# A change to a kernel

A Trainium2 kernel in Tile for eight cores. Each change is traced through the code before it is run; then its result is given, and at the end why.

## The inputs

From the reference program:

~~~python
D_MODEL = 2048
BATCH = 1
SEQ = 256
DEPTH = 2
N_A_LAYERS = DEPTH // 2
N_B_LAYERS = DEPTH - N_A_LAYERS
GDN_HEADS = 16
GDN_DK = 128
GDN_DV = 128
GDN_QK_WIDTH = GDN_HEADS * GDN_DK
GDN_V_WIDTH = GDN_HEADS * GDN_DV
GDN_CONV_CH = 2 * GDN_QK_WIDTH + GDN_V_WIDTH
GDN_PROJ = GDN_CONV_CH + GDN_V_WIDTH + 2 * GDN_HEADS
CONV_WIDTH = 4
CHUNK = 64
GDN_EPS = 1e-6
DIFF_HEADS = 16
DIFF_DK = D_MODEL // DIFF_HEADS // 2
DIFF_DV = 2 * DIFF_DK
DIFF_Q_WIDTH = 2 * DIFF_HEADS * DIFF_DK
DIFF_V_WIDTH = DIFF_HEADS * DIFF_DV
Q_BLOCK = 128
SUBLN_EPS = 1e-5
D_FF = 4 * D_MODEL
ALPHA = (2 * DEPTH) ** 0.25
BETA = (8 * DEPTH) ** -0.25
LN_EPS = 1e-5
kernel_name = "yoco_gdn_diffattn_hybrid"
_drawn_inputs = setup_float32
def setup_float32(seed: int = 0) -> dict:
    key = jax.random.key(0)
    ks = jax.random.split(key, 16)
    nrm = lambda k, shape, scale: jax.random.normal(k, shape, jnp.float32) * scale
    x = nrm(ks[0], (BATCH, SEQ, D_MODEL), 1.0)
    gdn_w_in = nrm(ks[1], (N_A_LAYERS, D_MODEL, GDN_PROJ), D_MODEL ** -0.5)
    gdn_conv_w = nrm(ks[2], (N_A_LAYERS, CONV_WIDTH, GDN_CONV_CH), CONV_WIDTH ** -0.5)
    gdn_a_log = jnp.log(jax.random.uniform(ks[3], (N_A_LAYERS, GDN_HEADS), jnp.float32, 1.0, 16.0))
    dt = jnp.exp(jax.random.uniform(ks[4], (N_A_LAYERS, GDN_HEADS), jnp.float32, math.log(1e-3), math.log(1e-1)))
    gdn_dt_bias = dt + jnp.log(-jnp.expm1(-dt))
    gdn_norm_w = 1.0 + nrm(ks[5], (N_A_LAYERS, GDN_DV), 0.02)
    gdn_w_out = nrm(ks[6], (N_A_LAYERS, GDN_V_WIDTH, D_MODEL), GDN_V_WIDTH ** -0.5 * BETA)
    diff_w_q = nrm(ks[7], (N_B_LAYERS, D_MODEL, DIFF_Q_WIDTH), D_MODEL ** -0.5)
    diff_lambda = nrm(ks[8], (N_B_LAYERS, 4, DIFF_DK), 0.1)
    diff_subln_w = 1.0 + nrm(ks[9], (N_B_LAYERS, DIFF_DV), 0.02)
    diff_w_o = nrm(ks[10], (N_B_LAYERS, DIFF_V_WIDTH, D_MODEL), DIFF_V_WIDTH ** -0.5 * BETA)
    shared_w_kv = nrm(ks[11], (D_MODEL, DIFF_Q_WIDTH + DIFF_V_WIDTH), D_MODEL ** -0.5)
    mlp_w_up = nrm(ks[12], (DEPTH, D_MODEL, D_FF), D_MODEL ** -0.5)
    mlp_w_down = nrm(ks[13], (DEPTH, D_FF, D_MODEL), D_FF ** -0.5 * BETA)
    ln_g = 1.0 + nrm(ks[14], (DEPTH, 2, D_MODEL), 0.02)
    ln_b = nrm(ks[15], (DEPTH, 2, D_MODEL), 0.02)
    return {"x": x, "gdn_w_in": gdn_w_in, "gdn_conv_w": gdn_conv_w, "gdn_a_log": gdn_a_log,
            "gdn_dt_bias": gdn_dt_bias, "gdn_norm_w": gdn_norm_w, "gdn_w_out": gdn_w_out,
            "diff_w_q": diff_w_q, "diff_lambda": diff_lambda, "diff_subln_w": diff_subln_w,
            "diff_w_o": diff_w_o, "shared_w_kv": shared_w_kv, "mlp_w_up": mlp_w_up,
            "mlp_w_down": mlp_w_down, "ln_g": ln_g, "ln_b": ln_b}
def setup_float32(seed=0):
    import zlib
    import numpy as np
    out = dict(_drawn_inputs(seed))
    spreads = {}
    factors = {'gdn_norm_w': 8.0, 'diff_subln_w': 21.499}
    for name, (base, spread) in spreads.items():
        noise = np.random.default_rng([zlib.crc32(name.encode()), seed]).standard_normal(out[name].shape)
        drawn = base * np.exp(spread * noise) if base else spread * noise
        out[name] = __import__('jax').numpy.asarray(drawn.astype(out[name].dtype))
    for name, factor in factors.items():
        out[name] = (out[name] * factor).astype(out[name].dtype)
    return out
def setup_inputs():
    return {k: jnp.asarray(v).astype(jnp.bfloat16) for k, v in setup_float32(0).items()}
~~~

## The kernel

This version passes the check below. Parts that the changes do not touch are left out, as marked.

~~~python
import math
import ml_dtypes
import numpy as np
import concourse.bass as bass
from concourse import mybir
BF = mybir.dt.bfloat16
F32 = mybir.dt.float32
ACT = mybir.ActivationFunctionType
ALU = mybir.AluOpType
AX = mybir.AxisListType
P = 128
KT = 16
ALPHA = 4.0 ** 0.25
LN_EPS = 1e-5
GDN_EPS = 1e-6
SUBLN_EPS = 1e-5
LAMBDA_INIT = 0.8 - 0.6 * math.exp(-0.3)
ALL = ("core_a", "core_b", "hbm")
GROUPS = [list(range(8))]
def input_shard_spec():
    return {
        "gdn_w_out": (None, None, ALL),
        "diff_w_q": (None, None, ALL),
        "diff_w_o": (None, None, ALL),
        "mlp_w_up": (None, None, ALL),
        "mlp_w_down": (None, ALL, None),
        "ln_g": (None, None, ALL),
        "ln_b": (None, None, ALL),
        "gdn_a_log": (None, ALL),
        "gdn_dt_bias": (None, ALL),
    }
def _constants():
# ... lines 33 to 38 left out
    triu = (i[:, None] <= i[None, :]).astype(np.float32)
    ident = np.eye(P, dtype=np.float32)
    neg = np.where(i[None, :] <= i[:, None], 0.0, -1e30).astype(np.float32)
    bf = np.concatenate([lv.reshape(P, 7 * P), triu, ident, neg], axis=1).astype(ml_dtypes.bfloat16)
    f32 = np.concatenate([triu, ident], axis=1).astype(np.float32)
    return bf, f32
def kernel(tc, ins, outs):
# ... lines 46 to 49 left out
    cf_d = nc.inline_tensor(cf_np, name="cf_table")
    from contextlib import ExitStack
    ET = mybir.EngineType
    SYNC = mybir.DependencyInfo(mybir.DependencyClass.Sync, mybir.DependencyReason.DATA)
    with ExitStack() as st:
# ... lines 55 to 60 left out
        gp = gst.enter_context(tc.sbuf_pool(name="gdn", bufs=1))
        def mm_tile(dt=F32, cols=512):
            return pmm.tile([P, cols], dt, name="mm")
        def sm_tile(dt=F32, cols=512):
            return psm.tile([P, cols], dt, name="sm")
        hist = []
        def load(eng, o, i, keep=8):
            ins_ = eng.dma_start(out=o, in_=i)
            if keep and len(hist) >= keep:
                tc.add_manual_dep(ins_.ins, hist[-keep].ins.name, SYNC, reason="bounded prefetch")
            hist.append(ins_)
        ones_f = const.tile([P, P], F32, name="ones_f")
        nc.vector.memset(ones_f[:], 1.0)
        warm = const.tile([P, 1], F32, name="warm")
        nc.scalar.activation(warm[:], ones_f[:, 0:1], ACT.Softplus)
        cbf = const.tile([P, 10 * P], BF, name="cbf")
        identt = const.tile([P, P], BF, name="identt")
        nc.scalar.dma_start(out=identt[:], in_=cbf_d[:, 8 * P:9 * P])
        ident = identt[:]
        pidv = nc.scalar.partition_id()
        xinb = wpool.tile([P, 4096], BF, name="w")
        xin = [xinb[:, h * 2048:(h + 1) * 2048] for h in range(2)]
        for h in range(2):
            for q in range(2):
                load(nc.sync, xin[h][:, q * 1024:(q + 1) * 1024], ins["x"][0, h * P:(h + 1) * P, q * 1024:(q + 1) * 1024])
        pid_sp = nc.sync.partition_id()
        cwn = const.tile([4, 3, 256], BF, name="cwn")
        nc.sync.dma_start(
            out=cwn[:],
            in_=ins["gdn_conv_w"][0].rearrange("j (s c) -> j s c", s=3)[:, :, bass.ds(pid_sp * 256, 256)])
        w_in = ins["gdn_w_in"][0]
        pidd = nc.vector.partition_id()
        cf = const.tile([P, 2 * P], F32, name="cf")
        nc.gpsimd.dma_start(out=cf[:], in_=cf_d[:, :])
        alog = const.tile([P, 2], BF, name="alog")
        dtb = const.tile([P, 2], BF, name="dtb")
        nc.gpsimd.dma_start(out=alog[:], in_=ins["gdn_a_log"][0, :].partition_broadcast(P))
        nc.gpsimd.dma_start(out=dtb[:], in_=ins["gdn_dt_bias"][0, :].partition_broadcast(P))
        nw = const.tile([P, P], BF, name="nw")
        sw = const.tile([P, P], BF, name="sw")
        lp = const.tile([P, 4, 64], BF, name="lp")
        lnn = const.tile([8, 256], BF, name="lnn")
        def late_loads():
            nc.gpsimd.dma_start(out=nw[:], in_=ins["gdn_norm_w"][0, :].partition_broadcast(P))
            nc.gpsimd.dma_start(out=sw[:], in_=ins["diff_subln_w"][0, :].partition_broadcast(P))
            nc.gpsimd.dma_start(
                out=lp[:].rearrange("p a b -> p (a b)"),
                in_=ins["diff_lambda"][0].rearrange("a b -> (a b)").partition_broadcast(P))
            nc.gpsimd.dma_start(out=lnn[0:4, :], in_=ins["ln_g"].rearrange("l s c -> (l s) c"))
            nc.gpsimd.dma_start(out=lnn[4:8, :], in_=ins["ln_b"].rearrange("l s c -> (l s) c"))
        lvmask = cbf[:, 0:7 * P].rearrange("p (l c) -> p l c", l=7)
        triu_b = cbf[:, 7 * P:8 * P]
# ... lines 113 to 115 left out
        onesD = const.tile([P, 1], BF, name="onesD")
        nc.vector.memset(onesD[:], 1.0 / 2048.0)
        nhalf = const.tile([P, 4], F32, name="nhalf")
        nc.vector.memset(nhalf[:], -0.5)
        epst = const.tile([P, 2], F32, name="epst")
        nc.vector.memset(epst[:, 0:1], 0.0)
        nc.vector.memset(epst[:, 1:2], LN_EPS / 8.0)
        def load_cols(src, c0, dyn, chunks=4, kt=KT, keep=2, eng=nc.sync):
            t = wpool.tile([P, 4096], BF, name="w")
            v = t[:].rearrange("p (k c) -> p k c", k=kt)
            ncol = 4096 // kt
            s = src[:, bass.ds((pidv if eng is nc.scalar else pid_sp) * ncol + c0, ncol)] if dyn else src[:, c0:c0 + ncol]
            s = s.rearrange("(k p) c -> p k c", p=P)
            step = kt // chunks
            for i in range(chunks):
                load(eng, v[:, i * step:(i + 1) * step, :], s[:, i * step:(i + 1) * step, :], keep)
            return v
        w_k = load_cols(w_in, 2048, True, keep=8, eng=nc.scalar)
        wabn = const.tile([P, KT, 32], BF, name="wabn")
        nc.scalar.dma_start(out=wabn[:], in_=w_in[:, 8192:8224].rearrange("(k p) c -> p k c", p=P))
        w_q = load_cols(w_in, 0, True, keep=8)
        nc.sync.dma_start(out=cbf[:], in_=cbf_d[:, :])
        w_v, w_z = [load_cols(w_in, 2048 * s, True, keep=8) for s in (2, 3)]
        xown_in = const.tile([P, 2, 256], BF, name="xown_in")
        nc.sync.dma_start(
            out=xown_in[:], in_=ins["x"][0, :, bass.ds(pid_sp * 256, 256)].rearrange("(h p) c -> p h c", p=P))
        gb3 = const.tile([P, 2, 256], BF, name="gb3")
# ... lines 143 to 156 left out
        for h in range(2):
            for n in names:
                if n in alias:
                    rb[n, h] = rb[alias[n], h]
                    continue
                shp, dt = ([P, 8, 2], F32) if n[0] == "s" else ([P, 8, 260 if n[0] == "x" else 256], BF)
                rb[n, h] = recv.tile(shp, dt, name=f"r_{n}{h}")
        cc = st.enter_context(tc.collective(
            replica_groups=GROUPS, shared_outs=[rb[n, h][:] for h in range(2) for n in names if n not in alias],
            sems=len(rb)))
        sem = {key: cc.sems[i] for i, key in enumerate(rb)}
        st.enter_context(tc.manual_schedule(engines={ET.PE, ET.DVE, ET.Activation, ET.Pool}))
        def send(key, src):
            cc.remote_dma_broadcast_einops(rb[key][:], src, remote_sem=sem[key], repeat="R p f -> S p R f")
        def send_a2a(key, src):
            cc.remote_dma_broadcast_einops(rb[key][:], src, remote_sem=sem[key], rearrange="R p S f -> S p R f")
        def recvd(key):
            cc.wait_inc(sem[key], 16, acquire=[rb[key][:]])
            return rb[key]
        xT = gp.tile([P, KT, 256], BF, name="xT")
        n = 0
        for h in range(2):
            for g in range(4):
                ps = mm_tile(BF, 1024)
                for q in range(4):
                    k = 4 * g + q
                    nc.tensor.transpose(ps[:, q * P:(q + 1) * P], xin[h][:, k * P:(k + 1) * P], ident)
                nc.vector.tensor_copy(xT[:, 4 * g:4 * g + 4, h * P:(h + 1) * P], ps[:, 0:512].rearrange("p (q c) -> p q c", q=4))
                n += 1
        def flat(ap):
            return ap.rearrange("p u c -> p (u c)")
        pbuf = gp.tile([P, 6, 259], BF, name="pbuf")
        nc.vector.memset(pbuf[:, :, 0:3], 0.0)
        diag = gp.tile([P, 6, 4, P], BF, name="diag")
        cw = const.tile([P, 6, 4], F32, name="cw")
        def make_diag(s, eng=nc.vector):
            for t in range(2):
                for j in range(4):
                    eng.tensor_scalar(diag[:, 2 * s + t, j, :], ident, cw[:, 2 * s + t, j:j + 1], None, op0=ALU.mult)
        def proj(s, w):
            for t in range(2):
                ps = mm_tile()
                for k in range(KT):
                    nc.tensor.matmul(ps[:, 0:256], w[:, k, t * P:(t + 1) * P], xT[:, k, :],
                                     start=(k == 0), stop=(k == KT - 1))
                    if k % 4 == 3 and k < KT - 1:
                        yield
                cp = nc.vector.tensor_copy if t else nc.scalar.copy
                cp(pbuf[:, 2 * s + t, 3:259], ps[:, 0:256])
                yield
        sl = {}
        def conv(s, split=False):
            ps = mm_tile()
            for hd in range(2):
                for h in range(2):
                    u = 2 * h + hd
                    for j in range(4):
                        nc.tensor.matmul(ps[:, u * P:(u + 1) * P], pbuf[:, 2 * s + hd, h * P + j:h * P + j + P],
                                         diag[:, 2 * s + hd, j, :], start=(j == 0), stop=(j == 3))
                if hd == 0:
                    yield
            th = gp.tile([P, 512], F32, name="th")
            nc.scalar.activation(th[:], ps[:], ACT.Tanh, scale=0.5)
            if split:
                yield
            t = gp.tile([P, 4, P], BF, name=f"sl{s}")
            nc.vector.scalar_tensor_tensor(t[:].rearrange("p u c -> p (u c)"), th[:], 1.0, ps[:], op0=ALU.add, op1=ALU.mult)
            sl[s] = t
            yield
        pk = proj(1, w_k)
        for _ in range(4):
            next(pk)
        ps = sm_tile(BF, 1024)
        for s in range(3):
            for t in range(2):
                i = 2 * s + t
                nc.tensor.transpose(ps[:, 4 * i:4 * i + 4], cwn[:, s, t * P:(t + 1) * P], ident[0:4, 0:4])
        nc.vector.tensor_copy(cw[:].rearrange("p a b -> p (a b)"), ps[:, 0:24])
        make_diag(2, nc.gpsimd)
        make_diag(1)
        for _ in pk:
            pass
        gps = sm_tile()
        for h in range(2):
            for k in range(KT):
                nc.tensor.matmul(gps[:, 32 * h:32 * h + 32], xT[:, k, h * P:(h + 1) * P], wabn[:, k, :],
                                 start=(k == 0), stop=(k == KT - 1))
        gs = gp.tile([P, 64], F32, name="gs")
        nc.vector.tensor_copy(gs[:], gps[:, 0:64])
        g4 = [P, 2, 2]
        gv = gs[:].rearrange("p (h c) -> p h c", h=2)
        av = gp.tile(g4, F32, name="av")
        nc.vector.tensor_tensor(av[:], gv[:, :, bass.ds(pidd * 2 + 16, 2)],
                                dtb[:].unsqueeze(1).to_broadcast(g4), op=ALU.add)
        bv = gp.tile(g4, F32, name="bv")
        nc.vector.tensor_copy(bv[:], gv[:, :, bass.ds(pidd * 2, 2)])
        spl = gp.tile(g4, F32, name="spl")
        nc.scalar.activation(spl[:], av[:], ACT.Softplus)
        ea = const.tile([P, 2], F32, name="ea")
        nc.scalar.activation(ea[:], alog[:], ACT.Exp)
        g = gp.tile([P, 4], F32, name="g")
        nc.vector.scalar_tensor_tensor(g[:].rearrange("p (h c) -> p h c", h=2), spl[:], -1.0,
                                       ea[:].unsqueeze(1).to_broadcast(g4), op0=ALU.mult, op1=ALU.mult)
        grow = gp.tile([P, 4, P], F32, name="grow")
        nc.vector.tensor_copy(grow[:], g[:].unsqueeze(2).to_broadcast([P, 4, P]))
        def sumsq(s, scale, eps, nm):
            ss = gp.tile([P, 4], F32, name="ss" + nm)
            junk = gp.tile([P, 4, P], BF, name="junk")
            for u in range(4):
                if u % 2:
                    nc.vector.scalar_tensor_tensor(junk[:, u, :], sl[s][:, u, :], scale, sl[s][:, u, :],
                                                   op0=ALU.mult, op1=ALU.mult, accum_out=ss[:, u:u + 1])
                else:
                    nc.scalar.activation(junk[:, u, :], sl[s][:, u, :], ACT.Square, scale=scale ** 0.5, accum_out=ss[:, u:u + 1])
            r = gp.tile([P, 4], F32, name="r" + nm)
            nc.gpsimd.tensor_scalar(r[:], ss[:], eps, None, op0=ALU.add)
            nc.gpsimd.tensor_tensor(r[:], r[:], nhalf[:, 0:4], op=ALU.pow)
            return r
        def run(gen):
            for _ in gen:
                pass
        kT = gp.tile([P, 4, 2, P], BF, name="kT")
        qn = gp.tile([P, 6, P], BF, name="qn")
        qT = gp.tile([P, 6, P], BF, name="qT")
        vb = gp.tile([P, 4, P], BF, name="vb")
        kx = gp.tile([P, 4, P], BF, name="kx")
        AT = gp.tile([P, 4, P], BF, name="AT")
        rqe = gp.tile([P, 2], F32, name="rqe")
        nwh = const.tile([P, P], BF, name="nwh")
        zw = {}
        def z_gen(h):
            zps = mm_tile()
            for k in range(KT):
                nc.tensor.matmul(zps[:, 0:256], xT[:, k, h * P:(h + 1) * P], w_z[:, k, :],
                                 start=(k == 0), stop=(k == KT - 1))
                if k % 4 == 3 and k < KT - 1:
                    yield
            zt = gp.tile([P, 256], F32, name=f"zt{h}")
            nc.scalar.activation(zt[:], zps[:, 0:256], ACT.Tanh, scale=0.5)
            yield
            nc.vector.scalar_tensor_tensor(zt[:], zt[:], 1.0, zps[:, 0:256], op0=ALU.add, op1=ALU.mult)
            zw[h] = gp.tile([P, 2, P], BF, name=f"zw{h}")
            nc.vector.tensor_tensor(zw[h][:], zt[:].rearrange("p (h c) -> p h c", h=2),
                                    nwh[:].unsqueeze(1).to_broadcast([P, 2, P]), op=ALU.mult)
        def filler():
            yield from proj(0, w_q)
            yield from proj(2, w_v)
            yield from conv(0)
            rq = sumsq(0, float(P), P * 4 * GDN_EPS, "q")
            cv = conv(2)
            next(cv)
            yield
            nc.vector.tensor_tensor(rqe[:], rq[:, 2:4], eg[:, 2:4], op=ALU.mult)
            for u in range(4):
                nc.vector.tensor_scalar(qn[:, u, :], sl[0][:, u, :], rq[:, u:u + 1], None, op0=ALU.mult)
            for d in range(2):
                nc.vector.tensor_scalar(qn[:, 4 + d, :], sl[0][:, 2 + d, :], rqe[:, d:d + 1], None, op0=ALU.mult)
            nc.gpsimd.tensor_scalar(nwh[:], nw[:], 0.5, None, op0=ALU.mult)
            yield from cv
            tp = sm_tile(BF, 1024)
            for i in range(6):
                nc.tensor.transpose(tp[:, i * P:(i + 1) * P], qn[:, i, :], ident)
            nc.vector.tensor_copy(flat(qT[:]), tp[:, 0:768])
            yield
            for u in range(4):
                nc.vector.tensor_scalar(vb[:, u, :], sl[2][:, u, :], hb[:, u:u + 1], None, op0=ALU.mult)
            zg = z_gen(0)
            next(zg)
            yield
            at_ = sm_tile()
            for u in range(4):
                nc.tensor.matmul(at_[:, u * P:(u + 1) * P], kT[:, u, 0, :], qT[:, u, :], start=True, stop=True)
            nc.vector.tensor_tensor(flat(AT[:]), at_[:], flat(mdec[:]), op=ALU.mult)
            yield
            yield from zg
            yield from z_gen(1)
        fl = filler()
        def fill(n):
            for _ in range(n):
                next(fl, None)
        ck = conv(1, True)
        next(ck)
        next(ck)
        gq = sm_tile()
        nc.tensor.matmul(gq[:, 0:4], triu_f, g[:], start=True, stop=True)
        nc.tensor.matmul(gq[:, 4:8], ones_f[:], g[:], start=True, stop=True)
        gr = sm_tile()
        for u in range(4):
            nc.tensor.matmul(gr[:, u * P:(u + 1) * P], grow[:, u, :], triu_f, start=True, stop=True)
        G = gp.tile([P, 8], F32, name="G")
        nc.vector.tensor_copy(G[:], gq[:, 0:8])
        next(ck)
        fill(2)
        rk = sumsq(1, 1.0, 4 * GDN_EPS, "k")
        late_loads()
        gl = gp.tile([P, 4], F32, name="gl")
        nc.vector.tensor_tensor(gl[:], G[:, 4:8], G[:, 0:4], op=ALU.subtract)
        dec = gp.tile([P, 4, P], F32, name="dec")
# ... lines 355 to 357 left out
        edec = gp.tile([P, 4, P], BF, name="edec")
        tb = gp.tile(g4, F32, name="tb")
        nc.scalar.activation(tb[:], bv[:], ACT.Tanh, scale=0.5)
        eg = gp.tile([P, 8], F32, name="eg")
        nc.scalar.activation(eg[:, 0:4], G[:, 0:4], ACT.Exp)
        nc.scalar.activation(eg[:, 4:8], gl[:], ACT.Exp)
        nc.scalar.activation(edec[:], dec[:], ACT.Exp)
        beta = gp.tile([P, 4], F32, name="beta")
        nc.vector.tensor_scalar(beta[:], tb[:].rearrange("p h c -> p (h c)"), 1.0, 0.5, op0=ALU.add, op1=ALU.mult)
        hb = gp.tile([P, 4], F32, name="hb")
        nc.vector.tensor_scalar(hb[:], beta[:], 0.5, None, op0=ALU.mult)
        mdec = gp.tile([P, 4, P], BF, name="mdec")
        mdec0 = gp.tile([P, 4, P], BF, name="mdec0")
        fill(4)
        rkb = gp.tile([P, 4], F32, name="rkb")
        nc.vector.tensor_tensor(rkb[:], rk[:], beta[:], op=ALU.mult)
        rkx = gp.tile([P, 4], F32, name="rkx")
        kn = gp.tile([P, 4, 2, P], BF, name="kn")
        kTf = kT[:].rearrange("p u i c -> p (u i c)")
        tpa, tpb = sm_tile(BF, 1024), sm_tile(BF, 1024)
        ua = sm_tile()
        U = gp.tile([P, 4, P], BF, name="U")
        Ul = gp.tile([P, 7, 4, P], BF, name="Ul")
        E0 = gp.tile([P, 4, P], BF, name="E0")
        D0 = gp.tile([P, 4, P], BF, name="D0")
        for u in range(4):
            nc.vector.tensor_scalar(kn[:, u, 0, :], sl[1][:, u, :], rk[:, u:u + 1], None, op0=ALU.mult)
            if u < 2:
                nc.scalar.activation(kn[:, u, 1, :], sl[1][:, u, :], ACT.Copy, scale=rkb[:, u:u + 1])
            else:
                nc.vector.tensor_scalar(kn[:, u, 1, :], sl[1][:, u, :], rkb[:, u:u + 1], None, op0=ALU.mult)
        nc.vector.tensor_tensor(mdec[:], edec[:], triu_b.unsqueeze(1).to_broadcast([P, 4, P]), op=ALU.mult)
        nc.vector.tensor_tensor(mdec0[:], mdec[:], lvmask[:, 0, :].unsqueeze(1).to_broadcast([P, 4, P]), op=ALU.mult)
        fill(1)
        for u in range(4):
            for i in range(2):
                tp = tpa if u < 2 else tpb
                nc.tensor.transpose(tp[:, (2 * (u % 2) + i) * P:(2 * (u % 2) + i + 1) * P], kn[:, u, i, :], ident)
        nc.scalar.copy(kTf[:, 0:512], tpa[:, 0:512])
        nc.vector.tensor_copy(kTf[:, 512:1024], tpb[:, 0:512])
        make_diag(0)
        fill(1)
        for u in range(4):
            nc.tensor.matmul(ua[:, u * P:(u + 1) * P], kT[:, u, 0, :], kT[:, u, 1, :], start=True, stop=True)
        uac = gp.tile([P, 4, P], BF, name="uac")
        nc.scalar.copy(flat(uac[:]), ua[:])
        nc.vector.tensor_tensor(flat(Ul[:, 0]), flat(uac[:]), flat(mdec0[:]), op=ALU.mult)
        nc.vector.tensor_tensor(flat(U[:]), flat(uac[:]), flat(mdec[:]), op=ALU.mult)
        nc.vector.tensor_tensor(Ul[:, 1], U[:], lvmask[:, 1, :].unsqueeze(1).to_broadcast([P, 4, P]), op=ALU.mult)
        fill(2)
        dps = sm_tile(BF, 1024)
        for u in range(4):
            nc.tensor.transpose(dps[:, u * P:(u + 1) * P], Ul[:, 0, u, :], ident)
        for h in range(2):
            nc.vector.tensor_tensor(D0[:, 2 * h:2 * h + 2, :], ident.unsqueeze(1).to_broadcast([P, 2, P]),
                                    dps[:, 256 * h:256 * h + 256].rearrange("p (u c) -> p u c", u=2), op=ALU.subtract)
        nc.vector.tensor_tensor(E0[:], ident.unsqueeze(1).to_broadcast([P, 4, P]), Ul[:, 0], op=ALU.subtract)
        for n in range(2, 7):
            eng = nc.vector if n < 3 else nc.gpsimd
            eng.tensor_tensor(Ul[:, n], U[:], lvmask[:, n, :].unsqueeze(1).to_broadcast([P, 4, P]), op=ALU.mult)
        nc.vector.tensor_tensor(rkx[:, 0:2], rk[:, 0:2], eg[:, 4:6], op=ALU.mult)
        nc.vector.tensor_tensor(rkx[:, 2:4], rkb[:, 2:4], eg[:, 2:4], op=ALU.mult)
        for u in range(4):
            nc.gpsimd.tensor_scalar(kx[:, u, :], sl[1][:, u, :], rkx[:, u:u + 1], None, op0=ALU.mult)
        E = {h: E0[:, 2 * h:2 * h + 2, :] for h in range(2)}
        D = {h: D0[:, 2 * h:2 * h + 2, :] for h in range(2)}
        def inv_level(n):
            Pm, de, ee = {}, {}, {}
            for h in range(2):
                pp = sm_tile()
                for d in range(2):
                    nc.tensor.matmul(pp[:, d * P:(d + 1) * P], Ul[:, n, 2 * h + d, :], D[h][:, d, :], start=True, stop=True)
                Pm[h] = gp.tile([P, 2, P], BF, name=f"Pm{h}")
                nc.scalar.activation(flat(Pm[h][:]), pp[:, 0:256], ACT.Copy, scale=-1.0)
            fill(1)
            for h in range(2):
                if n < 6:
                    de = sm_tile()
                    for d in range(2):
                        nc.tensor.matmul(de[:, d * P:(d + 1) * P], E[h][:, d, :], Pm[h][:, d, :], start=True, stop=True)
                    D2 = gp.tile([P, 2, P], BF, name=f"D{h}_{n % 2}")
                    nc.vector.tensor_tensor(flat(D2[:]), flat(D[h]), de[:, 0:256], op=ALU.add)
                    D[h] = D2[:]
            for h in range(2):
                ee = sm_tile()
                for d in range(2):
                    dst = ee[:, d * P:(d + 1) * P]
                    nc.tensor.matmul(dst, ident, E[h][:, d, :], start=True, stop=False)
                    nc.tensor.matmul(dst, Pm[h][:, d, :], E[h][:, d, :], start=False, stop=True)
                E2 = gp.tile([P, 2, P], BF, name=f"E{h}_{n % 2}")
                (nc.vector.tensor_copy if n == 6 and h == 0 else nc.scalar.copy)(flat(E2[:]), ee[:, 0:256])
                E[h] = E2[:]
        fill(1)
        for n in range(1, 7):
            inv_level(n)
            fill(1)
        def rms_og(pool, o_ps, zwt, eps):
            return rms_gate(pool, o_ps, rms_r(pool, o_ps, eps), zwt)
        def rms_r(pool, o_ps, eps):
            junk = pool.tile([P, P], BF, name="rjunk")
            ss = pool.tile([P, 2], F32, name="rss")
            for hd in range(2):
                nc.scalar.activation(junk[:], o_ps[:, hd * P:(hd + 1) * P], ACT.Square,
                                     scale=P ** -0.5, accum_out=ss[:, hd:hd + 1])
            r = pool.tile([P, 2], F32, name="rrr")
            nc.vector.tensor_scalar(r[:], ss[:], eps, None, op0=ALU.add)
            nc.gpsimd.tensor_tensor(r[:], r[:], nhalf[:, 0:2], op=ALU.pow)
            return r
        def rms_gate(pool, o_ps, r, zwt):
            og = pool.tile([P, 2, P], BF, name="rog")
            for hd in range(2):
                nc.vector.scalar_tensor_tensor(og[:, hd, :], o_ps[:, hd * P:(hd + 1) * P], r[:, hd:hd + 1],
                                               zwt[:, hd, :], op0=ALU.mult, op1=ALU.mult)
            return og
        def rms_T(og, payload):
            pt = sm_tile(BF, 1024)
            for hd in range(2):
                nc.tensor.transpose(pt[:, hd * P:(hd + 1) * P], og[:, hd, :], ident)
            nc.vector.tensor_copy(payload, pt[:, 0:256])
        vnA, vnB = sm_tile(), mm_tile()
# ... lines 478 to 480 left out
        for d in range(2):
            nc.tensor.matmul(wp[:, d * P:(d + 1) * P], kx[:, 2 + d, :], E[1][:, d, :], start=True, stop=True)
        vnew = gp.tile([P, 4, P], BF, name="vnew")
        nc.vector.tensor_copy(flat(vnew[:, 0:2, :]), vnA[:, 0:256])
        nwT = gp.tile([P, 2, P], BF, name="nwT")
        nc.scalar.activation(flat(nwT[:]), wp[:, 0:256], ACT.Copy, scale=-1.0)
        fill(1)
        sps = sm_tile()
        for d in range(2):
            nc.tensor.matmul(sps[:, d * P:(d + 1) * P], kx[:, d, :], vnew[:, d, :], start=True, stop=True)
        oA = sm_tile()
        for d in range(2):
            nc.tensor.matmul(oA[:, d * P:(d + 1) * P], AT[:, d, :], vnew[:, d, :], start=True, stop=True)
        S = gp.tile([P, 2, P], BF, name="S")
        nc.scalar.copy(flat(S[:]), sps[:, 0:256])
        rA = rms_r(gp, oA, GDN_EPS)
        fill(1)
        for d in range(2):
            nc.tensor.matmul(vnB[:, d * P:(d + 1) * P], E[1][:, d, :], vb[:, 2 + d, :], start=True, stop=False)
            nc.tensor.matmul(vnB[:, d * P:(d + 1) * P], nwT[:, d, :], S[:, d, :], start=False, stop=True)
        nc.vector.tensor_copy(flat(vnew[:, 2:4, :]), vnB[:, 0:256])
        fill(1)
        oB = mm_tile()
        for d in range(2):
            dst = oB[:, d * P:(d + 1) * P]
            nc.tensor.matmul(dst, AT[:, 2 + d, :], vnew[:, 2 + d, :], start=True, stop=False)
            nc.tensor.matmul(dst, qT[:, 4 + d, :], S[:, d, :], start=False, stop=True)
        while 0 not in zw:
            fill(1)
        ogA = rms_gate(gp, oA, rA, zw[0])
        rB = rms_r(gp, oB, GDN_EPS)
        fill(2)
        payA = gp.tile([P, 256], BF, name="payA")
        rms_T(ogA, payA[:])
        send(("o", 0), payA[:])
        fill(20)
        payB = gp.tile([P, 256], BF, name="payB")
        rms_T(rms_gate(gp, oB, rB, zw[1]), payB[:])
        send(("o", 1), payB[:])
        lpm = const.tile([P, 2, 64], F32, name="lpm")
        nc.gpsimd.tensor_tensor(lpm[:], lp[:, 0::2, :], lp[:, 1::2, :], op=ALU.mult)
        swl = const.tile([P, P], BF, name="swl")
        nc.gpsimd.tensor_scalar(swl[:], sw[:], 1.0 - LAMBDA_INIT, None, op0=ALU.mult)
        xo = const.tile([P, 2, 256], BF, name="xo")
        ps = sm_tile(BF, 1024)
        for h in range(2):
            for t in range(2):
                nc.tensor.transpose(ps[:, (2 * h + t) * P:(2 * h + t + 1) * P], xown_in[:, h, t * P:(t + 1) * P], ident)
        nc.vector.tensor_copy(xo[:].rearrange("p h c -> p (h c)"), ps[:, 0:512])
        ps = sm_tile(BF, 1024)
        for t in range(2):
            nc.tensor.transpose(ps[:, 8 * t:8 * t + 8], lnn[:, t * P:(t + 1) * P], ident[0:8, 0:8])
        lnp = const.tile([P, 2, 8], F32, name="lnp")
        nc.vector.tensor_copy(lnp[:].rearrange("p a b -> p (a b)"), ps[:, 0:16])
        agn = const.tile([P, 2, 4], F32, name="agn")
        nc.vector.tensor_scalar(agn[:], lnp[:, :, 0:4], ALPHA, None, op0=ALU.mult)
        pays = {}
        for i in range(3):
            for h in range(2):
                pays[i, h] = const.tile([P, 2, 130], BF, name=f"ypay{i}{h}")
                nc.gpsimd.tensor_copy(pays[i, h][:, :, 128:129], lnp[:, :, i:i + 1])
                nc.gpsimd.tensor_copy(pays[i, h][:, :, 129:130], lnp[:, :, 4 + i:5 + i])
        xog = const.tile([P, 2, 256], BF, name="xog")
        for t in range(2):
            nc.vector.tensor_scalar(xog[:, :, t * P:(t + 1) * P], xo[:, :, t * P:(t + 1) * P], agn[:, t, 0:1], None,
                                    op0=ALU.mult)
        lps = const.tile([P, 2], F32, name="lps")
        nc.vector.tensor_reduce(lps[:], lpm[:], axis=AX.X, op=ALU.add)
        lpe = const.tile([P, 2], F32, name="lpe")
        nc.scalar.activation(lpe[:], lps[:], ACT.Exp)
        neglam = const.tile([P, 1], F32, name="neglam")
# ... lines 552 to 556 left out
        def ch_tile(h):
            return pch[h].tile([P, 512], F32, name=f"ch{h}")
        def ln_send(h, idx, psrc, res, resg, xkey):
            if resg is not None:
                pay = pays[idx, h]
                for t in range(2):
                    nc.vector.scalar_tensor_tensor(pay[:, t, 0:128], psrc[:, t * P:(t + 1) * P], lnp[:, t, idx:idx + 1],
                                                   resg[:, t * P:(t + 1) * P], op0=ALU.mult, op1=ALU.add)
                send((xkey, h), pay[:].rearrange("p t c -> p (t c)"))
            y = sb.tile([P, 256], BF, name="y")
            nc.vector.scalar_tensor_tensor(y[:], res, ALPHA, psrc, op0=ALU.mult, op1=ALU.add)
            y2 = sb.tile([P, 256], BF, name="y2")
            nc.scalar.activation(y2[:], y[:], ACT.Square)
            return y, y2
        def ln_part(h, idx, yy):
            sp = sm_tile()
            for c, src in enumerate(yy):
                for t in range(2):
                    nc.tensor.matmul(sp[:, c:c + 1], src[:, t * P:(t + 1) * P], onesD[:], start=(t == 0), stop=(t == 1))
            stt = sb.tile([P, 2], F32, name="stt")
            nc.vector.tensor_tensor(stt[:], sp[:, 0:2], epst[:], op=ALU.add)
            send((f"s{idx + 1}", h), stt[:])
        def ln_stats(h, idx):
            sall = recvd((f"s{idx + 1}", h))
            mv = sb.tile([P, 2], F32, name="mv")
            nc.vector.tensor_reduce(mv[:], sall[:].rearrange("p r s -> p s r"), axis=AX.X, op=ALU.add)
            nm = sb.tile([P, 1], F32, name="nm")
            nc.vector.tensor_scalar(nm[:], mv[:, 0:1], -1.0, None, op0=ALU.mult)
            var = sb.tile([P, 1], F32, name="var")
            nc.vector.scalar_tensor_tensor(var[:], mv[:, 0:1], nm[:], mv[:, 1:2], op0=ALU.mult, op1=ALU.add)
            r1 = sb.tile([P, 2], F32, name="r1")
            nc.gpsimd.tensor_tensor(r1[:, 0:1], var[:], nhalf[:, 0:1], op=ALU.pow)
            return r1, nm
        def ln_bcast(rn):
            r1, nm = rn
            nc.vector.tensor_tensor(r1[:, 1:2], r1[:, 0:1], nm[:], op=ALU.mult)
            bp = sm_tile()
            for c in range(2):
                nc.tensor.matmul(bp[:, c * P:(c + 1) * P], r1[:, c:c + 1].to_broadcast([P, P]), ident_f, start=True, stop=True)
            bs = sb.tile([P, 2, P], F32, name="bs")
            nc.scalar.copy(bs[:].rearrange("p a c -> p (a c)"), bp[:, 0:256])
            return bs
        def ln_own(h, idx, bs, keep):
            q2 = sb.tile([P, 2, P], F32, name="q2")
            t1 = sb.tile([P, 2, P], F32, name="t1")
            for t in range(2):
                nc.scalar.activation(q2[:, t, :], bs[:, 1, :], ACT.Identity, scale=lnp[:, t, idx:idx + 1],
                                     bias=lnp[:, t, 4 + idx:5 + idx])
            nc.vector.tensor_tensor(t1[:], pays[idx, h][:, :, 0:128], bs[:, 0:1, :].to_broadcast([P, 2, P]), op=ALU.mult)
            xo_ = sb.tile([P, 256], BF, name=f"x{idx}own")
            nc.vector.tensor_tensor(xo_[:].rearrange("p (t c) -> p t c", t=2), t1[:], q2[:], op=ALU.add)
            xg_ = sb.tile([P, 256], BF, name=f"x{idx}ownG")
# ... lines 609 to 613 left out
        def last_part(h):
            ps = fold(h, "a2")
            y = sb.tile([P, 256], F32, name="yl")
            stt = sb.tile([P, 2], F32, name="stl")
            nc.vector.scalar_tensor_tensor(y[:], ps[:, 0:256], 1.0, xtok[h][:], op0=ALU.mult, op1=ALU.add,
                                           accum_out=stt[:, 0:1])
            y2 = sb.tile([P, 256], BF, name="y2")
            nc.scalar.activation(y2[:], y[:], ACT.Square, scale=2048.0 ** -0.5, accum_out=stt[:, 1:2])
            send(("s4", h), stt[:])
            return y
        def last_ln(h, y):
            sall = recvd(("s4", h))
            mv = sb.tile([P, 2], F32, name="mv")
            nc.vector.tensor_reduce(mv[:], sall[:].rearrange("p r s -> p s r"), axis=AX.X, op=ALU.add)
            nm = sb.tile([P, 2], F32, name="nml")
            nc.vector.tensor_scalar(nm[:, 0:1], mv[:, 0:1], -1.0 / 2048.0 ** 2, None, op0=ALU.mult)
            nc.vector.tensor_scalar(mv[:, 1:2], mv[:, 1:2], LN_EPS, None, op0=ALU.add)
            var = sb.tile([P, 1], F32, name="var")
            nc.vector.scalar_tensor_tensor(var[:], mv[:, 0:1], nm[:, 0:1], mv[:, 1:2], op0=ALU.mult, op1=ALU.add)
            nc.vector.tensor_scalar(nm[:, 1:2], mv[:, 0:1], -1.0 / 2048.0, None, op0=ALU.mult)
            r1 = sb.tile([P, 2], F32, name="r1")
            nc.gpsimd.tensor_tensor(r1[:, 0:1], var[:], nhalf[:, 0:1], op=ALU.pow)
            t0 = sb.tile([P, 256], F32, name="tl0")
            nc.vector.scalar_tensor_tensor(t0[:], y[:], nm[:, 1:2], gb3[:, 0, :], op0=ALU.add, op1=ALU.mult)
            fp = sb.tile([P, 256], BF, name="fpay")
# ... lines 639 to 643 left out
        def folded(h, xkey):
            xa = recvd((xkey, h))
            nrhs = 130 if h == 0 else 128
            def rhs(k):
                return xa[:, k // 2, (k % 2) * 130:(k % 2) * 130 + nrhs]
            return rhs, nrhs
        def fold_cols(h, key, ps, n):
            v = ps[:, 0:n * 130].rearrange("p (n c) -> p n c", n=n) if h == 0 else \
                ps[:, 0:n * 128].rearrange("p (n c) -> p n c", n=n)
            if h == 0:
                t = const.tile([P, n, 2], F32, name=f"cf_{key}")
                nc.scalar.copy(t[:], v[:, :, 128:130])
                coefs[key] = t
            return v[:, :, 0:128], coefs[key]
        def rest(cft, n, bs, tag):
            q = sb.tile([P, n, P], BF, name="q_" + tag)
            for i in range(n):
                nc.scalar.activation(q[:, i, :], bs[:, 1, :], ACT.Identity, scale=cft[:, i, 0:1], bias=cft[:, i, 1:2])
            return q
        def denorm(v, cft, n, bs, tag, q=None):
            if q is None:
                q = rest(cft, n, bs, tag)
            m1 = sb.tile([P, n, P], F32, name="m_" + tag)
            nc.vector.tensor_tensor(m1[:], v, bs[:, 0:1, :].to_broadcast([P, n, P]), op=ALU.mult)
            return m1, q
        def out_proj(h, w, okey):
            o = recvd((okey, h))
            ps = ch_tile(h)
            for t in range(2):
                for k in range(KT):
                    nc.tensor.matmul(ps[:, t * P:(t + 1) * P], w[:, k, t * P:(t + 1) * P],
                                     o[:, k // 2, (k % 2) * P:(k % 2 + 1) * P], start=(k == 0), stop=(k == KT - 1))
                if t == 0:
                    if okey == "o2":
                        ln_own(h, 1, lnb[h], xr[1])
                    yield "O0"
            return ps
        def mlp(h, l, idx, xkey, akey, keep):
            rhs, nr = folded(h, xkey)
            hT = sb.tile([P, 8, P], BF, name="hT")
            bs = None
            for lo, hi in ((0, 3), (3, 6), (6, 8)):
# ... lines 686 to 706 left out
                nc.vector.scalar_tensor_tensor(hT[:, lo:hi, :], m1[:], 0.0, m1[:], op0=ALU.max, op1=ALU.mult)
                yield "B" if lo == 0 else f"U{hi - 1}"
            pay = sb.tile([P, 8, 256], BF, name="apay")
            for c in range(4):
# ... lines 711 to 718 left out
                else:
# ... lines 720 to 723 left out
                    if c == 2:
                        tp = sm_tile(BF, 1024)
                        for t in range(2):
                            nc.tensor.transpose(tp[:, t * P:(t + 1) * P], keep[h][0][:, t * P:(t + 1) * P], ident)
                        xt = sb.tile([P, 256], F32, name="xt")
                        nc.scalar.activation(xt[:], tp[:, 0:256], ACT.Copy, scale=ALPHA)
                        xtok[h] = xt
                (nc.vector.tensor_copy if c % 2 else nc.scalar.copy)(
                    pay[:, 2 * c:2 * c + 2, :].rearrange("p a b -> p (a b)"), ps[:])
                if c == 0:
# ... lines 734 to 737 left out
        def fold(h, akey):
            a = recvd((akey, h))
            ps = sm_tile()
            for r in range(8):
                nc.tensor.matmul(ps[:, 0:256], ident, a[:, r, :], start=(r == 0), stop=(r == 7))
            return ps
        kTs = const.tile([P, 2, 256], BF, name="kTs")
        vs = const.tile([P, 2, 256], BF, name="vs")
        qz = {}
        for h in range(2):
            qz[h] = const.tile([P, 2, 2, P], BF, name=f"qz{h}")
            nc.gpsimd.memset(qz[h][:], 0.0)
        def attn_proj(h, w, tag):
            rhs, nr = frhs[h]
            ps = ch_tile(h)
            for t in range(2):
                for k in range(KT):
                    nc.tensor.matmul(ps[:, t * nr:(t + 1) * nr], w[:, k, t * P:(t + 1) * P], rhs(k),
                                     start=(k == 0), stop=(k == KT - 1))
                if t == 0:
                    yield tag + "0"
            return ps
        frhs = {}
        lnb = {}
        def attn(h, keep):
            frhs[h] = folded(h, "x2")
            psk = yield from attn_proj(h, wkv_k, "K")
            yield "K1"
            rn = ln_stats(h, 1)
            yield "N"
            psq = yield from attn_proj(h, wq, "Q")
            yield "Q1"
            bs = ln_bcast(rn)
# ... lines 771 to 777 left out
            yield "B"
            psv = yield from attn_proj(h, wkv_v, "V")
            v, cft = fold_cols(h, "v", psv, 2)
            m1, q = denorm(v, cft, 2, bs, "u2")
            vT = sb.tile([P, 2, P], BF, name="vT")
# ... lines 783 to 785 left out
            pm = sb.tile([P, 2, 2, 256], BF, name="pm")
            mx = sb.tile([P, 4], F32, name="mx")
            sm = sb.tile([P, 4], F32, name="sms")
            nb = sb.tile([P, 4], F32, name="nb")
            ri = sb.tile([P, 2, 2], F32, name="ri")
            at = sb.tile([P, 2, 256], BF, name="at")
            t1 = sb.tile([P, 2, 256], BF, name="at1")
            sps = []
            for hd in range(2):
                ps = sm_tile()
                sps.append(ps)
                for c in range(2):
                    d = ps[:, c * 256:c * 256 + nk]
                    nc.tensor.matmul(d, qz[h][:, hd, c, :], kTs[:, hd, 0:nk], start=True, stop=False)
                    nc.tensor.matmul(ps[:, c * 256 + nk - P:c * 256 + nk], ident, negm, start=False, stop=True)
            for hd in range(2):
                ps = sps[hd]
# ... lines 803 to 805 left out
                for c in range(2):
                    i = 2 * hd + c
                    nc.scalar.activation(pm[:, hd, c, 0:nk], ps[:, c * 256:c * 256 + nk], ACT.Exp, scale=0.125,
                                         bias=nb[:, i:i + 1], accum_out=sm[:, i:i + 1])
            for hd in range(2):
# ... lines 811 to 817 left out
            for t in range(2):
                nc.tensor.transpose(vtp[:, t * P:(t + 1) * P], vT[:, t, :], ident)
            nc.scalar.copy(vs[:, h, :], vtp[:, 0:256])
            tp = sm_tile(BF, 1024)
            for hd in range(2):
                for b in range(h + 1):
                    nc.tensor.transpose(tp[:, (2 * hd + b) * P:(2 * hd + b + 1) * P], at[:, hd, b * P:(b + 1) * P], ident)
            aT = sb.tile([P, 2, 2, P], BF, name="aT")
            tv = tp[:, 0:512].rearrange("p (h b c) -> p h b c", h=2, b=2)
            nc.vector.tensor_copy(aT[:, :, 0:h + 1, :], tv[:, :, 0:h + 1, :])
            yield "T"
            o_ps = sm_tile()
            for hd in range(2):
                for b in range(h + 1):
                    nc.tensor.matmul(o_ps[:, hd * P:(hd + 1) * P], aT[:, hd, b, :], vs[:, b, hd * P:(hd + 1) * P],
                                     start=(b == 0), stop=(b == h))
            ro = rms_r(sb, o_ps, SUBLN_EPS)
            yield "P"
            og = rms_gate(sb, o_ps, ro, swl[:].unsqueeze(1).to_broadcast([P, 2, P]))
            pay = sb.tile([P, 256], BF, name="pay")
            rms_T(og, pay[:])
# ... lines 839 to 842 left out
        def chain(h):
            def norm(idx, ps, res, resg, xkey, tag):
                yy = ln_send(h, idx, ps[:, 0:256], res, resg, xkey)
                yield tag
                ln_part(h, idx, yy)
                yield "M"
            ps = yield from out_proj(h, w_out, "o")
            yield from norm(0, ps, xo[:, h, :], xog[:, h, :], "x1", "O1")
            yield from mlp(h, 0, 0, "x1", "a1", xr[0])
            ps = fold(h, "a1")
            yield from norm(1, ps, xr[0][h][0][:], xr[0][h][1][:], "x2", "F")
            yield from attn(h, xr[1])
            ps = yield from out_proj(h, wo, "o2")
            yield from norm(2, ps, xr[1][h][0][:], xr[1][h][1][:], "x3", "O1")
            yield from mlp(h, 1, 2, "x3", "a2", xr[2])
            y = last_part(h)
            yield "F"
# ... lines 860 to 865 left out
        for c in order:
            next(ch["ab".index(c)], None)
        for c in ch:
            for _ in c:
                pass
~~~

## The check

Each version is built for the chip and then run in the instruction-level simulator with its race detector on. The run must end, and the outputs must be finite and agree with the reference within bounds. A version can fail by a data race, a semaphore race, a deadlock, NaN or inf, wrong values, a read of memory that it has not written, or a refusal by the build. The simulator fills memory that was never written with NaN and refuses most reads of bytes that still belong to an earlier tile. Tile gives a tile its slot at its first write; tiles of one tag take their slots in the order in which the code first writes them, while other ready work may be reordered; a deadlock over slots is found when the kernel is built.

## Change 1, to the kernel above

~~~diff
--- before.py
+++ after.py
@@ -89,7 +89,6 @@
             out=cwn[:],
             in_=ins["gdn_conv_w"][0].rearrange("j (s c) -> j s c", s=3)[:, :, bass.ds(pid_sp * 256, 256)])
         w_in = ins["gdn_w_in"][0]
-        pidd = nc.vector.partition_id()
         cf = const.tile([P, 2 * P], F32, name="cf")
         nc.gpsimd.dma_start(out=cf[:], in_=cf_d[:, :])
         alog = const.tile([P, 2], BF, name="alog")
@@ -173,6 +172,7 @@
         def recvd(key):
             cc.wait_inc(sem[key], 16, acquire=[rb[key][:]])
             return rb[key]
+        pidd = nc.vector.partition_id()
         xT = gp.tile([P, KT, 256], BF, name="xT")
         n = 0
         for h in range(2):
@@ -300,19 +300,20 @@
                                     nwh[:].unsqueeze(1).to_broadcast([P, 2, P]), op=ALU.mult)
         def filler():
             yield from proj(0, w_q)
-            yield from proj(2, w_v)
+            pv = proj(2, w_v)
+            for _ in range(4):
+                next(pv)
+                yield
             yield from conv(0)
             rq = sumsq(0, float(P), P * 4 * GDN_EPS, "q")
-            cv = conv(2)
-            next(cv)
-            yield
+            yield from pv
             nc.vector.tensor_tensor(rqe[:], rq[:, 2:4], eg[:, 2:4], op=ALU.mult)
             for u in range(4):
                 nc.vector.tensor_scalar(qn[:, u, :], sl[0][:, u, :], rq[:, u:u + 1], None, op0=ALU.mult)
             for d in range(2):
                 nc.vector.tensor_scalar(qn[:, 4 + d, :], sl[0][:, 2 + d, :], rqe[:, d:d + 1], None, op0=ALU.mult)
             nc.gpsimd.tensor_scalar(nwh[:], nw[:], 0.5, None, op0=ALU.mult)
-            yield from cv
+            yield from conv(2)
             tp = sm_tile(BF, 1024)
             for i in range(6):
                 nc.tensor.transpose(tp[:, i * P:(i + 1) * P], qn[:, i, :], ident)
@@ -337,6 +338,7 @@
         ck = conv(1, True)
         next(ck)
         next(ck)
+        fill(3)
         gq = sm_tile()
         nc.tensor.matmul(gq[:, 0:4], triu_f, g[:], start=True, stop=True)
         nc.tensor.matmul(gq[:, 4:8], ones_f[:], g[:], start=True, stop=True)
@@ -382,10 +384,7 @@
         D0 = gp.tile([P, 4, P], BF, name="D0")
         for u in range(4):
             nc.vector.tensor_scalar(kn[:, u, 0, :], sl[1][:, u, :], rk[:, u:u + 1], None, op0=ALU.mult)
-            if u < 2:
-                nc.scalar.activation(kn[:, u, 1, :], sl[1][:, u, :], ACT.Copy, scale=rkb[:, u:u + 1])
-            else:
-                nc.vector.tensor_scalar(kn[:, u, 1, :], sl[1][:, u, :], rkb[:, u:u + 1], None, op0=ALU.mult)
+            nc.vector.tensor_scalar(kn[:, u, 1, :], sl[1][:, u, :], rkb[:, u:u + 1], None, op0=ALU.mult)
         nc.vector.tensor_tensor(mdec[:], edec[:], triu_b.unsqueeze(1).to_broadcast([P, 4, P]), op=ALU.mult)
         nc.vector.tensor_tensor(mdec0[:], mdec[:], lvmask[:, 0, :].unsqueeze(1).to_broadcast([P, 4, P]), op=ALU.mult)
         fill(1)
@@ -395,7 +394,6 @@
                 nc.tensor.transpose(tp[:, (2 * (u % 2) + i) * P:(2 * (u % 2) + i + 1) * P], kn[:, u, i, :], ident)
         nc.scalar.copy(kTf[:, 0:512], tpa[:, 0:512])
         nc.vector.tensor_copy(kTf[:, 512:1024], tpb[:, 0:512])
-        make_diag(0)
         fill(1)
         for u in range(4):
             nc.tensor.matmul(ua[:, u * P:(u + 1) * P], kT[:, u, 0, :], kT[:, u, 1, :], start=True, stop=True)
@@ -412,13 +410,12 @@
             nc.vector.tensor_tensor(D0[:, 2 * h:2 * h + 2, :], ident.unsqueeze(1).to_broadcast([P, 2, P]),
                                     dps[:, 256 * h:256 * h + 256].rearrange("p (u c) -> p u c", u=2), op=ALU.subtract)
         nc.vector.tensor_tensor(E0[:], ident.unsqueeze(1).to_broadcast([P, 4, P]), Ul[:, 0], op=ALU.subtract)
+        make_diag(0)
         for n in range(2, 7):
             eng = nc.vector if n < 3 else nc.gpsimd
             eng.tensor_tensor(Ul[:, n], U[:], lvmask[:, n, :].unsqueeze(1).to_broadcast([P, 4, P]), op=ALU.mult)
         nc.vector.tensor_tensor(rkx[:, 0:2], rk[:, 0:2], eg[:, 4:6], op=ALU.mult)
         nc.vector.tensor_tensor(rkx[:, 2:4], rkb[:, 2:4], eg[:, 2:4], op=ALU.mult)
-        for u in range(4):
-            nc.gpsimd.tensor_scalar(kx[:, u, :], sl[1][:, u, :], rkx[:, u:u + 1], None, op0=ALU.mult)
         E = {h: E0[:, 2 * h:2 * h + 2, :] for h in range(2)}
         D = {h: D0[:, 2 * h:2 * h + 2, :] for h in range(2)}
         def inv_level(n):
@@ -450,16 +447,19 @@
         fill(1)
         for n in range(1, 7):
             inv_level(n)
+            if n == 3:
+                for u in range(4):
+                    nc.gpsimd.tensor_scalar(kx[:, u, :], sl[1][:, u, :], rkx[:, u:u + 1], None, op0=ALU.mult)
             fill(1)
         def rms_og(pool, o_ps, zwt, eps):
             return rms_gate(pool, o_ps, rms_r(pool, o_ps, eps), zwt)
-        def rms_r(pool, o_ps, eps):
+        def rms_r(pool, o_ps, eps, tag=""):
             junk = pool.tile([P, P], BF, name="rjunk")
-            ss = pool.tile([P, 2], F32, name="rss")
+            ss = pool.tile([P, 2], F32, name="rss" + tag)
             for hd in range(2):
                 nc.scalar.activation(junk[:], o_ps[:, hd * P:(hd + 1) * P], ACT.Square,
                                      scale=P ** -0.5, accum_out=ss[:, hd:hd + 1])
-            r = pool.tile([P, 2], F32, name="rrr")
+            r = pool.tile([P, 2], F32, name="rrr" + tag)
             nc.vector.tensor_scalar(r[:], ss[:], eps, None, op0=ALU.add)
             nc.gpsimd.tensor_tensor(r[:], r[:], nhalf[:, 0:2], op=ALU.pow)
             return r
@@ -507,8 +507,8 @@
             nc.tensor.matmul(dst, qT[:, 4 + d, :], S[:, d, :], start=False, stop=True)
         while 0 not in zw:
             fill(1)
+        rB = rms_r(gp, oB, GDN_EPS, "b")
         ogA = rms_gate(gp, oA, rA, zw[0])
-        rB = rms_r(gp, oB, GDN_EPS)
         fill(2)
         payA = gp.tile([P, 256], BF, name="payA")
         rms_T(ogA, payA[:])
~~~

### Trace

1. The diff, hunk by hunk.
 - `pidd = nc.vector.partition_id()` moves from before `cf` to after `recvd`, inside the manual schedule. It touches a VectorE register value.
 - `filler()`: the eight pieces of `proj(2, w_v)` are split into four, then `conv(0)` and `sumsq`, then the rest. `conv(2)` is started later. Tags include "mm", "th", "sl0" and "sl2".
 - `fill(3)` is added after the second `next(ck)`.
 - `kn[:, u, 1, :]` goes to VectorE for every u.
 - `make_diag(0)` moves from after the `kTf` copies to after `E0`. It writes `diag[:, 0:2]`.
 - The four `kx` writes move from before the levels to after `inv_level(3)`.
 - `rms_r` gains `tag`, with tags "rss"/"rrr" and "rssb"/"rrrb". `rB` moves before `ogA`.

2. The `pidd` move. The first printed uses are `gv[:, :, bass.ds(pidd * 2 + 16, 2)]` and the `bv` copy, both after the new line. `load_cols` uses `pidv` and `pid_sp`, never `pidd`. Lines 143 to 156, between the two places, are left out, and no use there is assumed. Among printed lines each use follows its definition.

3. How many `next` calls does each part of the filler take? In `proj`, for each t, the line `if k % 4 == 3 and k < KT - 1: yield` fires at k = 3, 7 and 11, which is three yields, and one more follows the copy to `pbuf`. So t=0 gives four, t=1 gives four, and a whole projection gives eight.
 - Calls 1 to 8 run `proj(0, w_q)`. Call 1 ends at k=3 of t=0, call 4 after the t=0 copy, and call 8 after the t=1 copy, which fills `pbuf[:, 1, 3:259]`.
 - Calls 9 to 12 run the loop `for _ in range(4): next(pv); yield`. Call 12 ends after the copy into `pbuf[:, 4]`.
 - Call 13 leaves the loop and enters `yield from conv(0)`. It takes an mm tile and emits the hd=0 matmuls, stopping at `if hd == 0: yield`.

4. What does call 13 read? In `conv(0)` with hd=0, h runs over 0, 1 and j over 0..3. The operands are `pbuf[:, 0, h*128+j : h*128+j+128]` and `diag[:, 0, j, :]`. Eight matmuls read all four 128-column blocks of `diag[:, 0]`. `pbuf[:, 0]` was written by call 4, with its three leading columns zeroed by `memset`. `diag[:, 0]` is written only by `make_diag(0)`, through `diag[:, 2 * s + t, j, :]` with s=0, t=0. The earlier `make_diag(2, nc.gpsimd)` and `make_diag(1)` write rows 4, 5 and 2, 3.

5. Which call number has been reached when the new `make_diag(0)` is emitted? Printed fills, in code order:
 - `fill(3)` after `next(ck)`: calls 1 to 3.
 - `fill(2)` after the third `next(ck)`: calls 4 and 5.
 - `fill(4)` after `mdec0` is made: calls 6 to 9.
 - `fill(1)` after the `mdec0` product: call 10.
 - `fill(1)` after the `kTf` copies: call 11.
 - `fill(2)` after `Ul[:, 1]`: calls 12 and 13.
 
 Then come the `dps` transposes, `D0`, `E0`, and only then `make_diag(0)`. The sum 3+2+4+1+1+2 is 13, so call 13 comes before the write. Lines 355 to 357 are left out; a fill there could only raise the count.

6. Does the same count agree with the version that passes? There the fills before `make_diag(0)` were 2+4+1 = 7, and `conv(0)` began at call 17, after two full projections of 8. At the fill before `dps` the count was 10. The old order therefore had margin; the new filler lowers the start from 17 to 13 and the new `fill(3)` raises the count by three.

7. Could dependency tracking or reordering put the write first? Tile derives dependencies from the order in which accesses are traced. A read traced before `make_diag(0)` gets a write-after-read edge, which makes the write wait for the read. The block is also under `manual_schedule` for PE, DVE, Activation and Pool. Nothing printed makes the PE wait for a write that is traced later. The tile `diag` already has its slot from the rows 2 to 5, so the slot does not stop it either. On every schedule the eight matmuls read bytes of `diag[:, 0]` that no instruction has written.

8. What follows from the read? Those bytes hold the simulator's NaN, or an older tile's data if the slot was used before. The product enters PSUM columns of hd=0, then `th` and `sl[0]`, then q. The second half, `diag[:, 1]`, is used by call 14, which comes at the `fill(1)` after the `kx` place and before the levels, hence after `make_diag(0)`, and is sound.

9. The remaining places. `kn[:, u, 1, :]` on VectorE reads bf16 `sl[1]` and the fp32 `rkb`, written just above by `nc.vector.tensor_tensor(rkb[:], ...)`; the operands are SBUF and a [P,1] pointer scalar, which the Trainium skill's page on VectorE admits. Closed.

10. `kx` after level 3: its readers are `wp` and `sps`, after level 6, and its inputs `rkx` and `sl[1]` are written before. `sl[1]` has one tag, "sl1", written once. Closed by the `wp` line standing after the loop.

11. `fill(3)` between the parts of `ck`: the third `next(ck)` is the reader of `ps` on VectorE; its own operands need only `th` and earlier matmuls, not the new projection matmuls. If these had to wait for the mm slot that the `ps` of `conv(1)` holds, a cycle would form; the slot count of the mm pool is not printed.

12. `rB` before `ogA`: without separate tags, `rB` would need the one slot of "rrr" while `rA` awaits its reader. The name `"rrr" + tag` gives "rrrb", so that clash does not occur. `rjunk` is never read. The `rqe` product needs `eg` and comes after `yield from pv`, past call 13, when `eg` has been emitted.

13. Weighing. The one fault found is certain: call 13 falls in `fill(2)` before `make_diag(0)`, so `conv(0)` reads `diag[:, 0]` unwritten, eight matmuls ahead of its writes. NaN further on would be the consequence, and the read itself comes first. The forecast is a failure by a read of memory that was never written.

Verdict before the run: it reads memory that it has not written, or goes out of bounds (chance of passing: 3 in 100).

### Result

The version read memory that it had not written, or went out of bounds.

~~~text
concourse.bass_interp.WorkerFailure: Worker process crashed during simulation: 1 (exit code 1), 2 (exit code 1), 3 (exit code 1), 4 (exit code 1), 5 (exit code 1), 6 (exit code 1), 7 (exit code 1), 8 (exit code 1)
Worker 1 raised RuntimeError: Attempt to read data for sbuf tensor diag_354 (id: 68) accessed memory that's uninitialized
(The other workers' errors are in this exception's `raised`, and on stderr.)
~~~

## Trying a fix

Step 5 found this fault: call 13, the second of `fill(2)` before `dps`, precedes `make_diag(0)`. The message's uninitialized `diag_354` is the `diag` tile whose row 0 `conv(0)` reads there. The repair writes rows 0 and 1 before that fill.

~~~diff
--- before.py
+++ after.py
@@ -403,4 +403,5 @@
         nc.vector.tensor_tensor(flat(U[:]), flat(uac[:]), flat(mdec[:]), op=ALU.mult)
         nc.vector.tensor_tensor(Ul[:, 1], U[:], lvmask[:, 1, :].unsqueeze(1).to_broadcast([P, 4, P]), op=ALU.mult)
+        make_diag(0)
         fill(2)
         dps = sm_tile(BF, 1024)
@@ -411,5 +412,4 @@
                                     dps[:, 256 * h:256 * h + 256].rearrange("p (u c) -> p u c", u=2), op=ALU.subtract)
         nc.vector.tensor_tensor(E0[:], ident.unsqueeze(1).to_broadcast([P, 4, P]), Ul[:, 0], op=ALU.subtract)
-        make_diag(0)
         for n in range(2, 7):
             eng = nc.vector if n < 3 else nc.gpsimd
~~~

Printed fills before the new place sum to 11, so call 13 now follows the writes of `diag[:, 0:2]`, which need only `cw` and `ident`. VectorE does them after `Ul[:, 1]`, whose producers are already queued, so no cycle closes. The later order stays: `qT` at call 21, `vb` at 22, `AT` at 23, `zw[0]` at 27. The remaining risk is an mm slot order, since z's second tile now starts before `vnB` and `oB`; two slots would still suffice. Chance of passing: 90 in 100.

The patched version passed the check.

The run confirms that `make_diag(0)` before `fill(2)` supplies both rows in time; no chip ran the patched version. The patch cures the fault and keeps the other hunks, none of them tested alone. It gives up the place after `E0`: VectorE's eight products are again issued ahead of `D0` and `E0`. The build found no slot deadlock, but this does not show how many slots the mm pool has. The count of 11 also rests on the left-out lines 355 to 357; the pass fits at most one further call there. The printed lines show no other place to mend.

## Why change 1 failed

The rule that decides the case comes from the check's description and the code: a read traced before any write of its bytes finds uninitialised memory, and a write traced later is ordered after that read, so it cannot supply the value.

What protected these lines before the change was only the distance between two call counts, the one at which the producer was issued and the one at which the generator first read. That distance kept the writes traced ahead of the reads, and only in that order does Tile make the reads wait for the writes.

A chip would be harmed too (not run): the matmuls would multiply whatever SBUF held and spoil q.

The trace in hindsight. The forecast was right. Step 5 decided it, with step 3's start of `conv(0)`, and both hold. Step 5 allowed for a fill in the left-out lines 355 to 357 and noted that it could only raise the count. Step 2 left lines 143 to 156 open, and step 11 spoke without the slot count of the mm pool; the patched version keeps both the `pidd` move and `fill(3)`, so its pass closes those doubts for the simulator. No second fault was named, and none showed.

To carry over. When a generator's pieces are reordered, fills are added and a producer is moved later, recount the `next` calls traced before the producer's new place against the call at which the generator first reads its output.
